# A change to a kernel

A Trainium2 kernel in Tile. Each change is traced through the code before it is run; then its result is given, and at the end why.

## The inputs

From the reference program:

~~~python
D_MODEL = 1024
BATCH = 1
SEQ = 512
DEPTH = 2
MIX_WIDTH = D_MODEL
ATTN_HEADS = 8
ATTN_HEAD_DIM = 64
ATTN_DIM = ATTN_HEADS * ATTN_HEAD_DIM
CONV_DIM = D_MODEL // 4
CONV_WIDTH = 3
POOL_WINDOWS = (2, 4, 8, 16)
N_POOL_GROUPS = len(POOL_WINDOWS)
POOL_DIM = D_MODEL // 4
POOL_GD = POOL_DIM // N_POOL_GROUPS
D_FF = 2816
Q_BLOCK = 128
RMS_EPS = 1e-6
SPLIT_SIZES = (ATTN_DIM, ATTN_DIM, ATTN_DIM, CONV_DIM, CONV_DIM, CONV_DIM, POOL_DIM)
IN_PROJ_WIDTH = sum(SPLIT_SIZES)
SPLIT_POINTS = tuple(int(v) for v in np.cumsum(SPLIT_SIZES)[:-1])
kernel_name = "hybrid_sbattn_shortconv_pool_macaron"
_drawn_inputs = setup_inputs
def setup_inputs(seed: int = 0) -> dict:
    key = jax.random.key(seed)
    ks = jax.random.split(key, 11)
    f32 = jnp.float32
    x = jax.random.normal(ks[0], (BATCH, SEQ, D_MODEL), f32)
    norm_g = 1.0 + 0.05 * jax.random.normal(ks[1], (DEPTH, 6, D_MODEL), f32)
    ffn_w_gate = jax.random.normal(ks[2], (DEPTH, 2, D_MODEL, D_FF), f32) * D_MODEL ** -0.5
    ffn_w_up = jax.random.normal(ks[3], (DEPTH, 2, D_MODEL, D_FF), f32) * D_MODEL ** -0.5
    ffn_w_down = jax.random.normal(ks[4], (DEPTH, 2, D_FF, D_MODEL), f32) * D_FF ** -0.5
    w_in = jax.random.normal(ks[5], (DEPTH, D_MODEL, IN_PROJ_WIDTH), f32) * D_MODEL ** -0.5
    conv_w = jax.random.normal(ks[6], (DEPTH, CONV_WIDTH, CONV_DIM), f32) * CONV_WIDTH ** -0.5
    pool_w = jax.random.normal(ks[7], (DEPTH, N_POOL_GROUPS, POOL_GD, POOL_GD), f32) * POOL_GD ** -0.5
    pool_scale = 1.0 + 0.05 * jax.random.normal(ks[8], (DEPTH, POOL_DIM), f32)
    w_out = jax.random.normal(ks[9], (DEPTH, MIX_WIDTH, D_MODEL), f32) * MIX_WIDTH ** -0.5
    return {"x": x, "norm_g": norm_g, "ffn_w_gate": ffn_w_gate, "ffn_w_up": ffn_w_up,
            "ffn_w_down": ffn_w_down, "w_in": w_in, "conv_w": conv_w, "pool_w": pool_w,
            "pool_scale": pool_scale, "w_out": w_out}
def setup_inputs(seed=0):
    import zlib
    import numpy as np
    out = dict(_drawn_inputs(seed))
    spreads = {}
    factors = {}
    for name, (base, spread) in spreads.items():
        noise = np.random.default_rng([zlib.crc32(name.encode()), seed]).standard_normal(out[name].shape)
        drawn = base * np.exp(spread * noise) if base else spread * noise
        out[name] = __import__('jax').numpy.asarray(drawn.astype(out[name].dtype))
    for name, factor in factors.items():
        out[name] = (out[name] * factor).astype(out[name].dtype)
    return out
~~~

## The kernel

This version passes the check below.

~~~python
from contextlib import ExitStack
import numpy as np
import concourse.bass as bass
import concourse.tile as tile
from concourse import mybir
from concourse._compat import with_exitstack
F32 = mybir.dt.float32
F32R = mybir.dt.float32r
AF = mybir.ActivationFunctionType
ALU = mybir.AluOpType
PSUM = bass.MemoryType.PSUM
P = 128
T = 512
D = 1024
KB = D // P
DFF = 2816
FB = DFF // P
CHUNKS = (6, 8, 8)
DEPTH = 2
HALF = T // 2
WINDOWS = (2, 4, 8, 16)
PAD = 16
EPS = 1e-6
UNIT = KB * P
TAIL = 4
HEAD = 3
POOL_UNITS = (0, 2, 4, 6)
D_SUMS, D_SCORES, D_VALUES, D_LAST, D_QUERY = 8.0, 3.5, 1.5, 6.0, 3.0
C_ID, C_ONE, C_TRI, C_MASK = 0, P, 2 * P, 3 * P
C_INVW = 4 * P
C_INV16 = C_INVW + 2
C_G = C_INV16 + 2 * PAD
C_CONV = C_G + DEPTH * 6 * KB
C_PSC = C_CONV + DEPTH * 2 * 3
C_END = C_PSC + DEPTH * 2
IN_ORDER = (0, 4, 14, 16, 1, 5, 12, 18, 2, 6, 19, 15, 3, 7, 17, 13)
def _units():
    out = []
    for l in range(DEPTH):
        for half in range(2):
            k0 = 0
            for c, n in enumerate(CHUNKS):
                for j in range(k0, k0 + n):
                    out.append(("gate", l, half, j, KB))
                    out.append(("up", l, half, j, KB))
                for n0 in range(KB):
                    out.append(("down", l, half, (k0, n, n0), n))
                k0 += n
            if half == 0:
                for i in range(4):
                    out.append(("v", l, 0, i, KB))
                for j in IN_ORDER:
                    out.append(("in", l, 0, j, KB))
                for n0 in range(KB):
                    out.append(("out", l, 0, n0, KB))
    return out
UNITS = _units()
ON_POOL = {i + j for i, u in enumerate(UNITS)
           if (u[0] == "gate" and u[3] == 0) or (u[0] == "v" and u[3] == 0) for j in POOL_UNITS}
@with_exitstack
def trunk_kernel(ctx: ExitStack, tc: tile.TileContext, xt: bass.AP, wu: bass.AP,
                 consts: bass.AP, poolw: bass.AP, out: bass.AP):
    nc = tc.nc
    cpool = ctx.enter_context(tc.tile_pool(name="cpool", bufs=1))
    wpool = ctx.enter_context(tc.tile_pool(name="wpool", bufs=1))
    apool = ctx.enter_context(tc.tile_pool(name="apool", bufs=1))
    ppool = ctx.enter_context(tc.tile_pool(name="ppool", bufs=1, space=PSUM))
    RAW, HL = 2, 6
    def f32(ap):
        return ap.bitcast(F32)
    raws, ready = {}, {}
    def load(i):
        n = UNITS[i][4] * P
        t = wpool.tile([P, UNIT], F32, tag="raw", bufs=RAW, name=f"raw{i}")
        nc.sync.dma_start(out=t[:, :n], in_=wu[i, :, :n])
        raws[i] = t
    def split(i):
        n = UNITS[i][4] * P
        raw = raws.pop(i)
        h = wpool.tile([P, UNIT], F32R, tag="wh", bufs=HL, name=f"wh{i}")
        lo = wpool.tile([P, UNIT], F32R, tag="wl", bufs=HL, name=f"wl{i}")
        nc.scalar.copy(h[:, :n], raw[:, :n])
        if i in ON_POOL:
            for o in range(0, n, n // 2):
                s = slice(o, o + n // 2)
                nc.gpsimd.tensor_tensor(lo[:, s], raw[:, s], f32(h[:, s]), op=ALU.subtract)
        else:
            nc.vector.tensor_tensor(lo[:, :n], raw[:, :n], f32(h[:, :n]), op=ALU.subtract)
        ready[i] = (h, lo)
    st = {"loaded": 0, "split": 0, "used": 0}
    def ahead(n_split):
        while st["split"] < min(len(UNITS), st["used"] + n_split):
            while st["loaded"] < min(len(UNITS), st["split"] + RAW):
                load(st["loaded"])
                st["loaded"] += 1
            split(st["split"])
            st["split"] += 1
    def take():
        ahead(HL - 1)
        i = st["used"]
        st["used"] += 1
        return ready.pop(i)
    cst = cpool.tile([P, C_END], F32, name="cst")
    nc.scalar.dma_start(out=cst, in_=consts)
    pw = cpool.tile([P, DEPTH * 2 * P], F32, name="pw")
    nc.scalar.dma_start(out=pw, in_=poolw)
    ident = cst[:, C_ID:C_ID + P]
    ones = cst[:, C_ONE:C_ONE + P]
    mask = cst[:, C_MASK:C_MASK + P]
    ntri = cpool.tile([P, P], F32R, name="ntri")
    none_ = cpool.tile([P, P], F32R, name="none_")
    nc.vector.tensor_copy(ntri, cst[:, C_TRI:C_TRI + P])
    nc.vector.tensor_scalar(none_, ones, -1.0, 0.0, op0=ALU.mult, op1=ALU.add)
    expo = cpool.tile([P, 2], F32, name="expo")
    nc.vector.memset(expo, -0.5)
    def gain(l, i, c):
        o = C_G + (l * 6 + i) * KB + c
        return cst[:, o:o + 1]
    x = cpool.tile([P, KB, T], F32, name="x")
    hH = [cpool.tile([P, T], F32R, name=f"hH{c}") for c in range(KB)]
    hL = [cpool.tile([P, T], F32R, name=f"hL{c}") for c in range(KB)]
    cnt = [0]
    def uid(s):
        cnt[0] += 1
        return f"{s}_{cnt[0]}"
    def tmp(shape=(P, T), dt=F32, tag="t", bufs=5):
        return apool.tile(list(shape), dt, tag=tag, bufs=bufs, name=uid(tag))
    def bank(tag="d", bufs=3):
        return ppool.tile([P, 512], F32, tag=tag, bufs=bufs, name=uid("ps" + tag))
    line = {"now": 0.0, "last": None}
    tasks, flags, waiting = [], set(), {}
    def after(later, earlier, why):
        tc.add_manual_dep(later.ins, earlier.ins.name,
                          mybir.DependencyInfo(mybir.DependencyClass.NoSync, mybir.DependencyReason.DATA),
                          reason=why)
    def mm(dst, w, r, start, stop, us=None):
        ins = nc.tensor.matmul(dst, w, r, start=start, stop=stop, skip_group_check=True)
        if line["last"] is not None:
            after(ins, line["last"], "order")
        line["last"] = ins
        line["now"] += max(0.108, r.shape[-1] * 0.00042) if us is None else us
    def step(task):
        try:
            task[0] = line["now"] + next(task[1])
        except StopIteration:
            tasks.remove(task)
    def poll():
        while True:
            due = [t for t in tasks if t[0] <= line["now"]]
            if not due:
                return
            step(min(due, key=lambda t: t[0]))
    def side(gen, delay):
        tasks.append([line["now"] + delay, gen])
    def need(flag):
        while flag not in flags:
            step(min(tasks, key=lambda t: t[0]))
    def done(flag):
        flags.add(flag)
        for f_ in waiting.pop(flag, ()):
            f_()
    def when(flag, f_):
        if flag in flags:
            f_()
        else:
            waiting.setdefault(flag, []).append(f_)
    def mm3(dst, wH, wL, rH, rL, start, stop):
        mm(dst, wH, rH, start, False)
        mm(dst, wH, rL, False, False)
        mm(dst, wL, rH, False, stop)
    def unit(dst, w, srcH, srcL, ts, kbs=range(KB), n=KB):
        wH, wL = w
        for kb in kbs:
            s = slice(kb * P, (kb + 1) * P)
            mm3(dst[:, ts], wH[:, s], wL[:, s], srcH[kb][:, ts], srcL[kb][:, ts],
                kb == 0, kb == n - 1)
            poll()
    def unit2(dsts, ws, srcH, srcL, ts):
        for kb in range(KB):
            s = slice(kb * P, (kb + 1) * P)
            for dst, (wH, wL) in zip(dsts, ws):
                mm3(dst[:, ts], wH[:, s], wL[:, s], srcH[kb][:, ts], srcL[kb][:, ts],
                    kb == 0, kb == KB - 1)
            poll()
    def load_set(i):
        ins = nc.scalar.add_instruction(mybir.InstLoadActFuncSet(
            name=nc.get_next_instruction_name(), act_func_set_id=i, engine=mybir.EngineType.Activation))
        if last_fn:
            after(ins, last_fn[-1], "activation table")
        last_load[:] = [ins]
    last_load, last_fn = [], []
    def fn(out_, in_, f_, **kw):
        ins = nc.scalar.activation(out_, in_, f_, **kw)
        if last_load:
            after(ins, last_load[0], "activation table")
        last_fn[:] = [ins]
    HS = (slice(0, HALF), slice(HALF, T))
    ALLT = slice(0, T)
    def new_sum():
        return tmp((P, HALF), tag="ss", bufs=4)
    def add_squares(ss, src, cs, hfs, eng):
        n, ts = len(cs), slice(hfs[0] * HALF, (hfs[-1] + 1) * HALF)
        q = tmp((P, n, len(hfs) * HALF), tag="pL", bufs=4)
        nc.scalar.activation(q, src[:, cs[0]:cs[-1] + 1, ts], AF.Square)
        for j, hf in enumerate(hfs):
            for i, c in enumerate(cs):
                qq = q[:, i, j * HALF:(j + 1) * HALF]
                if c == 0:
                    eng.tensor_copy(ss[hf], qq)
                else:
                    eng.tensor_tensor(ss[hf], ss[hf], qq, op=ALU.add)
    def rstd(ss, factor):
        ps = bank("s", 1)
        for b in range(2):
            mm(ps[:, b:b + 1], ss[:, b * P:(b + 1) * P], ones[:, 0:1], True, True, 0.22)
        ms = tmp((P, 2), tag="ms", bufs=4)
        nc.vector.tensor_scalar(ms, ps[:, 0:2], 1.0 / D, EPS, op0=ALU.mult, op1=ALU.add)
        r = tmp((P, 2), tag="r", bufs=4)
        nc.gpsimd.tensor_tensor(r, ms, expo, op=ALU.pow)
        dg = tmp((P, HALF), tag="pH", bufs=4)
        for b in range(2):
            nc.vector.tensor_scalar(dg[:, b * P:(b + 1) * P], ident, r[:, b:b + 1], factor,
                                    op0=ALU.mult, op1=ALU.mult)
        yield 2.2
        rb = bank("s", 1)
        mm(rb[:, :HALF], ones, dg, True, True, 0.43)
        return r, rb[:, :HALF]
    def prenorm_blocks(l, gi, c, hf, ss):
        ts = HS[hf]
        for k in (c, c + 1):
            g = gain(l, gi, k)
            nc.scalar.activation(hH[k][:, ts], x[:, k, ts], AF.Identity, scale=g)
            nc.vector.scalar_tensor_tensor(hL[k][:, ts], x[:, k, ts], g, f32(hH[k][:, ts]),
                                           op0=ALU.mult, op1=ALU.subtract)
        add_squares({hf: ss}, x, (c, c + 1), (hf,), nc.gpsimd if c < KB - 2 else nc.vector)
    def pre_rstd(key, ss, hf, rbs, rs):
        rs[hf], rb = yield from rstd(ss, 1.0)
        nc.vector.tensor_copy(rbs[:, HS[hf]], rb)
        done((key, "r", hf))
    def boundary(key, l, post, pre, factor, f, fss, hf, rbs, rs):
        ts = HS[hf]
        _, rb = yield from rstd(fss[hf], factor)
        ss = new_sum() if pre is not None else None
        for c in range(0, KB, 2):
            t = tmp((P, 2, HALF), tag="pH", bufs=4)
            for k in range(2):
                nc.vector.scalar_tensor_tensor(t[:, k, :], f[:, c + k, ts], gain(l, post, c + k), rb,
                                               op0=ALU.mult, op1=ALU.mult)
            if pre is not None:
                nc.vector.tensor_tensor(x[:, c:c + 2, ts], x[:, c:c + 2, ts], t, op=ALU.add)
                prenorm_blocks(pre[0], pre[1], c, hf, ss)
            else:
                eng = nc.vector if c % 4 else nc.gpsimd
                eng.tensor_tensor(x[:, c:c + 2, ts], x[:, c:c + 2, ts], t, op=ALU.add)
                nc.sync.dma_start(out=out[:, c:c + 2, ts], in_=x[:, c:c + 2, ts])
        done((key, "h", hf))
        if pre is not None:
            yield 9.5
            yield from pre_rstd(key, ss, hf, rbs, rs)
    def new_rbs():
        return tmp((P, T), tag="rb", bufs=2)
    def ffn(key, rbs, finish):
        f = apool.tile([P, KB, T], F32, tag="f", bufs=1, name=uid("f"))
        def evac(pg, pu, ts, hid):
            n = ts.stop - ts.start
            g = tmp()
            u = tmp()
            nc.vector.tensor_tensor(g[:, :n], pg[:, ts], rbs[:, ts], op=ALU.mult)
            nc.vector.tensor_tensor(u[:, :n], pu[:, ts], rbs[:, ts], op=ALU.mult)
            fn(g[:, :n], g[:, :n], AF.Silu)
            nc.vector.tensor_tensor(u[:, :n], g[:, :n], u[:, :n], op=ALU.mult)
            nc.scalar.copy(hid[0][:, ts], u[:, :n])
            nc.gpsimd.tensor_tensor(hid[1][:, ts], u[:, :n], f32(hid[0][:, ts]), op=ALU.subtract)
        def new_hid():
            return (apool.tile([P, T], F32R, tag="hidH", bufs=8, name=uid("hidH")),
                    apool.tile([P, T], F32R, tag="hidL", bufs=8, name=uid("hidL")))
        for c, n in enumerate(CHUNKS):
            hid = [new_hid() for _ in range(n)]
            j = 0
            if c == 0:
                ws = [(take(), take()) for _ in range(HEAD)]
                for hf in range(2):
                    need((key, "h", hf))
                    for (wg, wup), hd in zip(ws, hid):
                        pg, pu = bank("z", 4), bank("z", 4)
                        unit2((pg, pu), (wg, wup), hH, hL, HS[hf])
                        when((key, "r", hf), lambda a=(pg, pu, HS[hf], hd): evac(*a))
                    need((key, "r", hf))
                j = HEAD
            while j < n:
                wg, wup = take(), take()
                pg, pu = bank("z", 4), bank("z", 4)
                unit(pg, wg, hH, hL, ALLT)
                unit(pu, wup, hH, hL, ALLT)
                evac(pg, pu, ALLT, hid[j])
                j += 1
            hidH = [h[0] for h in hid]
            hidL = [h[1] for h in hid]
            last = c == len(CHUNKS) - 1
            def store(n0, ps, ts):
                if c == 0:
                    nc.scalar.copy(f[:, n0, ts], ps[:, ts])
                else:
                    nc.vector.tensor_tensor(f[:, n0, ts], f[:, n0, ts], ps[:, ts], op=ALU.add)
            if last:
                return project_out(f, hidH, hidL, n, store, finish)
            dense_out(range(KB), hidH, hidL, n, store)
    def dense_out(n0s, srcH, srcL, n, store, early=2, flag=None):
        first = []
        for i, n0 in enumerate(n0s):
            w = take()
            ps = bank()
            if i < early:
                unit(ps, w, srcH, srcL, ALLT, range(n - 1), n)
                first.append((n0, w, ps))
                if i < early - 1:
                    continue
                if flag is not None:
                    need(flag)
                for n0, w, ps in first:
                    unit(ps, w, srcH, srcL, ALLT, (n - 1,), n)
                    store(n0, ps, ALLT)
            else:
                unit(ps, w, srcH, srcL, ALLT, range(n), n)
                store(n0, ps, ALLT)
    def project_out(f, srcH, srcL, n, store, finish, **kw):
        fss = [new_sum() for _ in range(2)]
        def keep(n0, ps, ts):
            store(n0, ps, ts)
            add_squares(fss, f, (n0,), (0, 1), nc.gpsimd)
        dense_out(range(KB - TAIL), srcH, srcL, n, keep, **kw)
        ws = [take() for _ in range(TAIL)]
        for hf in range(2):
            for i in range(TAIL):
                n0 = KB - TAIL + i
                ps = bank()
                unit(ps, ws[i], srcH, srcL, HS[hf], range(n), n)
                store(n0, ps, HS[hf])
                add_squares(fss, f, (n0,), (hf,), nc.gpsimd if i < TAIL - 2 else nc.vector)
            side(finish(f, fss, hf), 2.0)
    def to_parts(dstH, dstL, src):
        nc.scalar.copy(dstH, src)
        nc.vector.tensor_tensor(dstL, src, f32(dstH), op=ALU.subtract)
    LAY = {(0, 0): (0, 0, 0, 256), (1, 0): (0, 256, 128, 128),
           (0, 1): (1, 0, 256, 256), (1, 1): (1, 256, 256, 256),
           (2, 1): (2, 0, 256, 256), (3, 1): (2, 256, 384, 128)}
    WIDTH = (384, 512, 384)
    TILES = (0, 2, 1)
    class Head:
        def __init__(self, qk, vs, p, e, mix):
            self.qk, self.vs, self.p, self.mix = qk, vs, p, mix
            self.rows = slice(e * 64, e * 64 + 64)
            self.z, self.sp, self.a = {}, {}, {}
        def scores(self):
            qH, qL, kH, kL = self.qk
            for ti in TILES:
                z = self.z[ti] = bank("z", 4)
                first = True
                for (kb, _), (tt, col, q0, n) in LAY.items():
                    if tt != ti:
                        continue
                    ks = slice(kb * P, (kb + 1) * P)
                    qs = slice(q0, q0 + n)
                    for i, (kk, qq) in enumerate(((kH, qH), (kH, qL), (kL, qH))):
                        mm(z[:, col:col + n], kk[self.rows, ks], qq[self.rows, qs], first, i == 2)
                        first = False
                n = WIDTH[ti]
                t = tmp()
                nc.scalar.activation(t[:, :n], z[:, :n], AF.Abs)
                fn(t[:, :n], t[:, :n], AF.Exp, scale=-1.0)
                fn(t[:, :n], t[:, :n], AF.Ln, bias=1.0)
                nc.vector.scalar_tensor_tensor(t[:, :n], z[:, :n], 0.0, t[:, :n],
                                               op0=ALU.max, op1=ALU.add)
                if ti != 1:
                    for col in (0, 256):
                        nc.vector.tensor_tensor(t[:, col:col + P], t[:, col:col + P], mask, op=ALU.mult)
                self.sp[ti] = self.parts(t, n)
        def parts(self, t, n):
            hi = tmp(dt=F32R, tag="pH", bufs=4)
            lo = tmp(dt=F32R, tag="pL", bufs=4)
            to_parts(hi[:, :n], lo[:, :n], t[:, :n])
            return hi, lo
        def sums(self):
            for ti in TILES:
                z = self.z[ti]
                for (kb, qh), (tt, col, q0, n) in LAY.items():
                    if tt != ti:
                        continue
                    todo = [(ntri, tt, col, col, n)]
                    for (k2, qh2), (t2, col2, q2, n2) in LAY.items():
                        if qh2 == qh and k2 > kb:
                            todo.append((none_, t2, col2, col + q2 - q0, n2))
                    for m, t2, c2, o, n2 in todo:
                        for part in self.sp[t2]:
                            mm(z[:, o:o + n2], m, part[:, c2:c2 + n2], False, True)
                n = WIDTH[ti]
                t = tmp()
                fn(t[:, :n], z[:, :n], AF.Exp)
                if ti != 1:
                    for col in (0, 256):
                        nc.vector.scalar_tensor_tensor(t[:, col:col + P], t[:, col:col + P], 2.0, mask,
                                                       op0=ALU.min, op1=ALU.mult)
                self.a[ti] = self.parts(t, n)
        def values(self):
            o = bank("z", 4)
            first = True
            ps = slice(self.p * P, (self.p + 1) * P)
            for (kb, _), (ti, col, q0, n) in LAY.items():
                vH, vL = self.vs[kb]
                aH, aL = self.a[ti]
                for vv, aa in ((vH, aH), (vL, aH), (vH, aL)):
                    mm(o[:, q0:q0 + n], vv[:, ps], aa[:, col:col + n], first, True)
                    first = False
            to_parts(self.mix[0][self.rows, :], self.mix[1][self.rows, :], o[self.rows, :])
    def mixer(key, l, rbs, finish, rs):
        mix = [(apool.tile([P, T], F32R, tag="hidH", bufs=8, name=uid("mixH")),
                apool.tile([P, T], F32R, tag="hidL", bufs=8, name=uid("mixL"))) for _ in range(KB)]
        vs = []
        vv = apool.tile([P, 8, T], F32R, tag="f", bufs=1, name=uid("v"))
        def values(wv, tb):
            ps = bank("z", 4)
            ts = slice(tb * P, (tb + 1) * P)
            for kb in range(KB):
                wH, wL = wv[kb // 2]
                cs = slice((kb % 2) * 512, (kb % 2) * 512 + 512)
                for i, (hh, ww) in enumerate(((hH, wH), (hH, wL), (hL, wH))):
                    mm(ps, hh[kb][:, ts], ww[:, cs], kb == 0 and i == 0, kb == KB - 1 and i == 2)
                poll()
            vs.append((vv[:, 2 * tb, :], vv[:, 2 * tb + 1, :]))
            def evac():
                vH, vL = vs[tb]
                r = rs[tb // 2][:, tb % 2:tb % 2 + 1]
                nc.scalar.activation(vH, ps, AF.Identity, scale=r)
                nc.vector.scalar_tensor_tensor(vL, ps, r, f32(vH), op0=ALU.mult, op1=ALU.subtract)
            when((key, "r", tb // 2), evac)
        def project():
            w = take()
            ps = bank()
            unit(ps, w, hH, hL, ALLT)
            return ps
        def query_out(p, factor, ps):
            t = tmp()
            nc.vector.scalar_tensor_tensor(t, ps, factor, rbs, op0=ALU.mult, op1=ALU.mult)
            a = tmp(dt=F32R, tag="qk", bufs=4)
            b = tmp(dt=F32R, tag="qk", bufs=4)
            to_parts(a, b, t)
            qk.setdefault(p, []).extend((a, b))
            ready[p] = line["now"] + D_QUERY
        def query(p, factor):
            query_out(p, factor, project())
        def conv_c(b):
            ps = project()
            cv[b] = tmp(tag="c", bufs=2)
            nc.vector.tensor_tensor(cv[b], ps, rbs, op=ALU.mult)
        def conv_h(b):
            ps = project()
            u = cv[b]
            t = tmp()
            nc.vector.tensor_tensor(t, ps, rbs, op=ALU.mult)
            nc.gpsimd.tensor_tensor(u, u, t, op=ALU.mult)
            o = C_CONV + (l * 2 + b) * 3
            y = cv[b] = tmp(tag="c", bufs=2)
            nc.vector.tensor_scalar(y, u, cst[:, o + 2:o + 3], None, op0=ALU.mult)
            for i in (1, 2):
                nc.vector.scalar_tensor_tensor(y[:, i:], u[:, :T - i], cst[:, o + 2 - i:o + 3 - i], y[:, i:],
                                               op0=ALU.mult, op1=ALU.add)
        def conv_b(b):
            ps = project()
            t = tmp()
            nc.vector.tensor_tensor(t, ps, rbs, op=ALU.mult)
            nc.gpsimd.tensor_tensor(t, t, cv[b], op=ALU.mult)
            to_parts(*mix[4 + b], t)
        def pool(b):
            ps = project()
            p_ = tmp(tag="c", bufs=2)
            nc.vector.tensor_tensor(p_, ps, rbs, op=ALU.mult)
            w0, w1 = WINDOWS[2 * b], WINDOWS[2 * b + 1]
            s = p_
            w = 1
            while w < w1:
                rows = slice(0, P) if 2 * w <= w0 else slice(64, P)
                s2 = tmp()
                if 2 * w > w0:
                    nc.gpsimd.tensor_copy(s2[0:64, :], s[0:64, :])
                nc.gpsimd.tensor_copy(s2[rows, :w], s[rows, :w])
                nc.gpsimd.tensor_tensor(s2[rows, w:], s[rows, w:], s[rows, :T - w], op=ALU.add)
                s = s2
                w *= 2
            d = pd[b] = tmp(tag="c", bufs=2)
            nc.vector.scalar_tensor_tensor(d, s, cst[:, C_INVW + b:C_INVW + b + 1], p_,
                                           op0=ALU.mult, op1=ALU.subtract)
            i16 = cst[:, C_INV16 + b * PAD:C_INV16 + (b + 1) * PAD]
            nc.vector.tensor_tensor(d[:, :PAD], s[:, :PAD], i16, op=ALU.mult)
            nc.vector.tensor_tensor(d[:, :PAD], d[:, :PAD], p_[:, :PAD], op=ALU.subtract)
        def pool_map(b):
            ps = bank()
            o = (l * 2 + b) * P
            mm(ps, pw[:, o:o + P], pd[b], True, True, 0.86)
            sc = cst[:, C_PSC + l * 2 + b:C_PSC + l * 2 + b + 1]
            mH, mL = mix[6 + b]
            nc.scalar.activation(mH, ps, AF.Identity, scale=sc)
            nc.vector.scalar_tensor_tensor(mL, ps, sc, f32(mH), op0=ALU.mult, op1=ALU.subtract)
        qk, cv, pd, ready = {}, {}, {}, {}
        def attention():
            prev = None
            for h in range(8):
                head = Head(qk[h // 2], vs, h // 2, h % 2, mix[h // 2])
                head.scores()
                done((key, "scores", h))
                gap = D_SUMS
                if prev is not None:
                    yield D_VALUES
                    prev.values()
                    gap -= D_VALUES + 1.6
                yield gap
                head.sums()
                if h < 7:
                    yield D_SCORES
                    if h % 2:
                        p = (h + 1) // 2
                        while p not in qk or len(qk[p]) < 4:
                            yield 1.0
                        yield ready[p] - line["now"]
                prev = head
            yield D_LAST
            prev.values()
            done((key, "mix"))
        wv = [take() for _ in range(4)]
        wq = [take() for _ in range(2)]
        pq = [bank() for _ in range(2)]
        for hf in range(2):
            need((key, "h", hf))
            values(wv, 2 * hf)
            values(wv, 2 * hf + 1)
            for w, ps in zip(wq, pq):
                unit(ps, w, hH, hL, HS[hf])
            need((key, "r", hf))
        query_out(0, 0.125, pq[0])
        query_out(0, 1.0, pq[1])
        load_set(6)
        side(attention(), D_QUERY)
        work = [
            lambda: conv_c(0), lambda: conv_h(0),
            lambda: query(1, 0.125), lambda: query(1, 1.0),
            lambda: conv_b(0), lambda: pool(0),
            lambda: query(2, 0.125), lambda: query(2, 1.0),
            lambda: (pool_map(0), pool(1)), lambda: conv_c(1),
            lambda: query(3, 0.125), lambda: query(3, 1.0),
            lambda: conv_h(1), lambda: (pool_map(1), conv_b(1)),
        ]
        for w in work:
            w()
        blocks = (4, 5, 6, 7, 0, 1, 2, 3)
        f = apool.tile([P, KB, T], F32, tag="f", bufs=1, name=uid("m"))
        def store(n0, ps, ts):
            nc.vector.tensor_copy(f[:, n0, ts], ps[:, ts])
        project_out(f, [mix[i][0] for i in blocks], [mix[i][1] for i in blocks], KB, store, finish,
                    early=3, flag=(key, "mix"))
        load_set(18)
    for hf in range(2):
        for c in range(0, KB, 2):
            nc.scalar.dma_start(out=x[:, c:c + 2, HS[hf]], in_=xt[:, c:c + 2, HS[hf]])
    rbs = new_rbs()
    rs = {}
    for hf in range(2):
        ss = new_sum()
        for c in range(0, KB, 2):
            prenorm_blocks(0, 0, c, hf, ss)
        done((0, "h", hf))
        side(pre_rstd(0, ss, hf, rbs, rs), 5.0 * (hf + 1))
    norms = [(l, i) for l in range(DEPTH) for i in (0, 2, 4)]
    for n, (l, i) in enumerate(norms):
        nrbs, nrs = new_rbs(), {}
        pre = norms[n + 1] if n + 1 < len(norms) else None
        def finish(f, fss, hf):
            return boundary(n + 1, l, i + 1, pre, 1.0 if i == 2 else 0.5, f, fss, hf, nrbs, nrs)
        if i == 2:
            mixer(n, l, rbs, finish, rs)
        else:
            ffn(n, rbs, finish)
        rbs, rs = nrbs, nrs
    while tasks:
        step(min(tasks, key=lambda t: t[0]))
def _tiles(w):
    k, n = w.shape
    return w.reshape(k // P, P, n // P, P).transpose(2, 1, 0, 3).reshape(n // P, P, (k // P) * P)
def _pack_units(ffn_w_gate, ffn_w_up, ffn_w_down, w_in, w_out):
    wu = np.zeros((len(UNITS), P, UNIT), np.float32)
    col = np.concatenate([np.asarray([4, 5, 6, 7, 0, 1, 2, 3])])
    gates = {(l, h): _tiles(ffn_w_gate[l, h]) for l in range(DEPTH) for h in range(2)}
    ups = {(l, h): _tiles(ffn_w_up[l, h]) for l in range(DEPTH) for h in range(2)}
    ins = {l: _tiles(w_in[l]) for l in range(DEPTH)}
    outs = {l: _tiles(w_out[l].reshape(KB, P, D)[col].reshape(D, D)) for l in range(DEPTH)}
    for i, (kind, l, half, j, n) in enumerate(UNITS):
        if kind == "gate":
            wu[i] = gates[l, half][j]
        elif kind == "up":
            wu[i] = ups[l, half][j]
        elif kind == "down":
            k0, nk, n0 = j
            w = ffn_w_down[l, half][k0 * P:(k0 + nk) * P, n0 * P:(n0 + 1) * P]
            wu[i, :, :nk * P] = w.reshape(nk, P, P).transpose(1, 0, 2).reshape(P, nk * P)
        elif kind == "in":
            wu[i] = ins[l][j]
        elif kind == "v":
            w = w_in[l][j * 2 * P:(j + 1) * 2 * P, D:D + 512]
            wu[i] = w.reshape(2, P, 512).transpose(1, 0, 2).reshape(P, 1024)
        elif kind == "out":
            wu[i] = outs[l][j]
    return wu
def _pack_consts(norm_g, conv_w, pool_scale):
    c = np.zeros((P, C_END), np.float32)
    i = np.arange(P)
    c[:, C_ID:C_ID + P] = np.eye(P)
    c[:, C_ONE:C_ONE + P] = 1.0
    c[:, C_TRI:C_TRI + P] = np.where(i[:, None] >= i[None, :], -1.0, 0.0)
    c[:, C_MASK:C_MASK + P] = np.where(i[:, None] < i[None, :], 1.0, 0.0)
    for b in range(2):
        for g in range(2):
            w = WINDOWS[2 * b + g]
            rows = slice(g * 64, g * 64 + 64)
            c[rows, C_INVW + b] = 1.0 / w
            c[rows, C_INV16 + b * PAD:C_INV16 + (b + 1) * PAD] = 1.0 / np.minimum(np.arange(1, PAD + 1), w)
    c[:, C_G:C_G + DEPTH * 6 * KB] = norm_g.reshape(DEPTH * 6 * KB, P).T
    c[:, C_CONV:C_CONV + DEPTH * 6] = conv_w.reshape(DEPTH, 3, 2, P).transpose(3, 0, 2, 1).reshape(P, DEPTH * 6)
    c[:, C_PSC:C_PSC + DEPTH * 2] = pool_scale.reshape(DEPTH * 2, P).T
    return c
def _pack_poolw(pool_w):
    w = np.zeros((P, DEPTH, 2, P), np.float32)
    for l in range(DEPTH):
        for g in range(4):
            r = (g % 2) * 64
            w[r:r + 64, l, g // 2, r:r + 64] = pool_w[l, g]
    return w.reshape(P, DEPTH * 2 * P)
def kernel(x, norm_g, ffn_w_gate, ffn_w_up, ffn_w_down, w_in, conv_w, pool_w, pool_scale, w_out):
    import concourse.bacc as _bacc
    from concourse.bass_utils import run_bass_kernel_spmd as _run
    arrays = {
        "in_xt_dram": np.ascontiguousarray(np.asarray(x)[0].reshape(T, KB, P).transpose(2, 1, 0)),
        "in_w_dram": _pack_units(*(np.asarray(w) for w in (ffn_w_gate, ffn_w_up, ffn_w_down, w_in, w_out))),
        "in_consts_dram": _pack_consts(np.asarray(norm_g), np.asarray(conv_w), np.asarray(pool_scale)),
        "in_poolw_dram": _pack_poolw(np.asarray(pool_w)),
    }
    nc = _bacc.Bacc("TRN2", target_bir_lowering=False, num_devices=1)
    args = [nc.dram_tensor(n, a.shape, F32, kind="ExternalInput").ap() for n, a in arrays.items()]
    args.append(nc.dram_tensor("out_0_dram", (P, KB, T), F32, kind="ExternalOutput").ap())
    with tile.TileContext(nc) as tc:
        trunk_kernel(tc, *args)
    r = _run(nc, [arrays], core_ids=[0])
    got = np.asarray(r.results[0]["out_0_dram"])
    return np.ascontiguousarray(got.transpose(2, 1, 0)).reshape(1, T, D)
~~~

## The check

Each version is built for the chip and then run in the instruction-level simulator with its race detector on. The run must end, and the outputs must be finite and agree with the reference within bounds. A version can fail by a data race, a semaphore race, a deadlock, NaN or inf, wrong values, a read of memory that it has not written, or a refusal by the build. The simulator fills memory that was never written with NaN and refuses most reads of bytes that still belong to an earlier tile. Tile gives a tile its slot at its first write; tiles of one tag take their slots in the order in which the code first writes them, while other ready work may be reordered; a deadlock over slots is found when the kernel is built.

## Change 1, to the kernel above

~~~diff
--- before.py
+++ after.py
@@ -22,7 +22,7 @@
 PAD = 16
 EPS = 1e-6
 UNIT = KB * P
-TAIL = 4
+TAIL = 6
 HEAD = 3
 POOL_UNITS = (0, 2, 4, 6)
 D_SUMS, D_SCORES, D_VALUES, D_LAST, D_QUERY = 8.0, 3.5, 1.5, 6.0, 3.0
@@ -222,9 +222,9 @@
             nc.vector.tensor_scalar(dg[:, b * P:(b + 1) * P], ident, r[:, b:b + 1], factor,
                                     op0=ALU.mult, op1=ALU.mult)
         yield 2.2
-        rb = bank("s", 1)
-        mm(rb[:, :HALF], ones, dg, True, True, 0.43)
-        return r, rb[:, :HALF]
+        ps = bank("s", 1)
+        mm(ps[:, :HALF], ones, dg, True, True, 0.43)
+        return r, ps[:, :HALF]
     def prenorm_blocks(l, gi, c, hf, ss):
         ts = HS[hf]
         for k in (c, c + 1):
@@ -239,7 +239,9 @@
         done((key, "r", hf))
     def boundary(key, l, post, pre, factor, f, fss, hf, rbs, rs):
         ts = HS[hf]
-        _, rb = yield from rstd(fss[hf], factor)
+        _, ps = yield from rstd(fss[hf], factor)
+        rb = tmp((P, HALF), tag="rbf", bufs=2)
+        nc.scalar.copy(rb, ps)
         ss = new_sum() if pre is not None else None
         for c in range(0, KB, 2):
             t = tmp((P, 2, HALF), tag="pH", bufs=4)
@@ -306,7 +308,7 @@
                 return project_out(f, hidH, hidL, n, store, finish)
             dense_out(range(KB), hidH, hidL, n, store)
     def dense_out(n0s, srcH, srcL, n, store, early=2, flag=None):
-        first = []
+        early, first = min(early, len(n0s)), []
         for i, n0 in enumerate(n0s):
             w = take()
             ps = bank()
~~~

### Trace

1. The diff, hunk by hunk.
 - `TAIL = 6`: `project_out` runs `dense_out` on `range(2)` and holds six weight units (tags `wh`, `wl`) over both halves. `d` banks, `add_squares` engines and emission times follow.
 - `rstd`: the second `s` bank is renamed from `rb` to `ps`.
 - `boundary`: new SBUF tile `rb`, tag `rbf`, `[128, 256]` fp32, two slots, filled from PSUM by `nc.scalar.copy(rb, ps)`.
 - `dense_out`: `early` is clamped to `len(n0s)`.

2. Does `dense_out` still finish every block? `n0s` is `range(2)` and has a length. FFN: `early = 2`. Mixer: `min(3, 2) = 2`. At i=0 the unit covers kb 0..6 and continues; at i=1 `i < early - 1` is 1 < 1, false, so `need(flag)` runs and the loop over `first` finishes and stores n0 = 0 and 1. The tail stores n0 = 2..7 for each half. All eight blocks are covered, and the non-tail calls keep `early = 2` with length 8.

3. Are the square sums initialised? `keep` calls `add_squares(fss, f, (0,), (0, 1), ...)`, and `c == 0` does `tensor_copy` into both halves. Blocks 2..5 add on GpSimd and 6, 7 on Vector (`i < TAIL - 2` is i < 4). Every operand there is in SBUF. The eight adds per half are complete.

4. Do six held units deadlock six slots? Let the tail units be u..u+5. Each `take` splits up to used+5, so the last splits through u+9 before any tail matmul is written. Writes of u+6..u+9 wait for u..u+3, released after their half-1 matmuls. Nothing in the tail reads u+6 or later. On `raw`, at most two loads wait behind a blocked split, and the output DMAs on that queue come only in the final phase, where no units remain. The blocked `scalar.copy` splits precede the tail's ACT work in code, but only their tag's order is fixed; other ready ACT work may pass them. No wait leads back, so no cycle.

5. Is `rb` written before it is read, and legal? `mm(ps[:, :HALF], ones, dg, ...)` writes all 256 columns; ACT copies all 256 into `rb`; Vector then reads `rb` as in1 of `scalar_tensor_tensor`. ScalarE may read PSUM by the Trainium skill's PSUM page, and the write goes to SBUF. The two Vector tensor inputs, `f` and `rb`, both start at partition 0, as does the gain scalar, so the skill's different-quadrant hang does not apply. `ps` exists by `yield from`. `pre_rstd` unpacks its own `rb`. The copy is fp32 to fp32, and Tile tracks both accesses.

6. Does the single `s` bank cycle? Each first bank is consumed by `tensor_scalar` in the same step, and each second one by `tensor_copy` or the new ACT copy in the same step. Every next use follows its releasing reader in code.

7. Space, in bytes per partition.
 - `cpool`: 2656 + 2048 + 512 + 512 + 32 + 16384·3 = 54912.
 - `wpool`: 8192 + 24576·2 = 57344.
 - `apool`: t 10240, pH 8192, pL 8192, ss 4096, ms and r 256, rb 4096, f 16384, hidH and hidL 32768, qk 8192, c 4096, rbf 2048; sum 98560.
 Total 210816. The SBUF page gives about 208 KiB = 212992 usable. 2176 bytes remain; the figure is approximate, so a small risk stays. PSUM is 3 + 4 + 1 = 8 banks, unchanged.

8. Emission times move. The half-1 tail is 6·24 matmuls at 0.108 = 15.6 µs, plus norm matmuls, about 16.9. Half 0's boundary steps fall near 2.0, 4.6 and 14.6, and the final row-broadcast near 17.2. So `pre_rstd` for half 0 begins inside the half-1 tail, before half 1's boundary at about 18.9. Can its matmul block PE for ever? It needs `ss`, made from `x`, half 0 of `f` and `q` tiles all written earlier in code. The writes of `hH` half 0 wait for older readers already on PE. `dg` (tag `pH`) is read by a matmul emitted 2.2 later; half 1's boundary takes its `pH` tiles after that, because `step` picks the smallest time. The `r` order becomes b0, p0, b1, p1, within four slots; `nrbs` takes the slot of the norm before the current one, whose readers are past.

9. Can the mixer's `vv` (tag `f`, one slot) now be first written before half 1's boundary reads the old `f`? `values(wv, 0)` lasts 24·0.215 = 5.2 µs, so `(key, "r", 0)` may be set during it and `evac` issued near the half-1 reads of `f`. If it comes first in code, `vv` waits for those reads. They need `fss[1]`, the `s` matmuls and the ACT copy. The PE work ahead of them uses two of four `z` banks and `d` banks, none waiting for `vv`; `values(wv, 2)` comes only after `need((key, "h", 1))`. The wait resolves.

10. Does the mixer's output projection read `mix` too early? Block order is 4..7, 0..3. The first unit reads mix 0, 1, 2 at kb 4..6. From attention's start on, no mixer time before this changes relative to that start: attention starts after both `r` flags, and its delays are relative to `line["now"]`. The second unit's first seven blocks also fall at the same times as before. Mix 3 (kb 7) is read only after `need(flag)`, now one unit earlier; it steps attention to `done((key, "mix"))` before any read of mix 3. The `q` tiles in `pL` still follow all attention parts.

11. Activation tables: the new copy is outside `fn`, but the ScalarE page says copy is in every set, so its place among loads is harmless.

12. Weighing: no fault was met. The riskiest new access is ACT's read of the `s` bank into `rbf`, closed by the full 256-column matmul before it and Tile's tracking. The six held units close because the tail reads none of the later splits. The remaining doubt is the 2176-byte margin. The forecast is a pass.

Verdict before the run: it passes the check (chance of passing: 84 in 100).

### Result

The version passed the check.

## Why change 1 passed

A near version read memory that it had not written, or went out of bounds:

~~~text
RuntimeError: Attempt to read data for sbuf tensor ss_512_4822 (id: 671) accessed memory that's potentially conflicting with
  - ss_184_2449 (line 127, id: 334)
~~~

From that version to this one:

~~~diff
--- before.py
+++ after.py
@@ -309,5 +309,5 @@
             dense_out(range(KB), hidH, hidL, n, store)
     def dense_out(n0s, srcH, srcL, n, store, early=2, flag=None):
-        first = []
+        early, first = min(early, len(n0s)), []
         for i, n0 in enumerate(n0s):
             w = take()
~~~

`TAIL = 6` makes `dense_out(range(KB - TAIL), ...)` a list of two blocks, while the mixer still passes `early=3`. Finishing happens only once `if i < early - 1:` is false.

With `early` 3 and i = 0, 1 that test is always true, so both units stop after kb 0..6. The loop ends without `need(flag)`, the kb 7 matmuls or `store`. `keep` is then never called, so `add_squares` never reaches `if c == 0: eng.tensor_copy(ss[hf], qq)`. The tail's `eng.tensor_tensor(ss[hf], ss[hf], qq, op=ALU.add)` would read a sum nobody wrote.

The near version's run shows this: the read of `ss_512_4822` met bytes of `ss_184_2449`, an older tile of tag `ss`, which has four slots. That the tile is a mixer sum is likely; the message gives no call, but the FFN's `early` of 2 finishes at i = 1.

`early, first = min(early, len(n0s)), []` gives 2, so block 1 triggers the flag, both last matmul groups, both stores and the copy that seeds each half. The deciding rule, from the code and the message: a sum must be written, here by its copy, before its first add, and the simulator refuses most reads of bytes that still belong to an earlier tile. With `TAIL = 4` the list had four blocks, so `early=3` finished at i = 2.

On a chip. No chip run of this version is shown, and a pass in the simulator leaves that open.

The trace in hindsight. The forecast was right. Step 2 decided it, by running the clamped loop over two blocks, for `early` of 2 and of 3; step 3 supplied the seed by `c == 0`. Neither ran the unclamped loop, where blocks 0 and 1 are never finished. 
Step 4 is false in "at most two loads wait behind a blocked split": with splits written through u+9, loads reach u+10; u+6 and u+7 can fill the two `raw` slots, so three, u+8, u+9 and u+10, wait. No cycle follows from that. Step 3's "eight adds per half" are one copy and seven adds. Step 8 adds each step's own matmuls to the next delay, but `task[0] = line["now"] + next(task[1])` reads the time before the step runs; with the polls counted, the last row-broadcast of half 0 falls near 16.5, inside the half-1 tail, and half 1's boundary near 19.3. The order of the `r` tiles that it names still holds. 
The pass settles, for the check, the doubts on the 2176-byte margin, the six held units and the `vv` wait.

To carry over. When a constant shortens a list that a loop walks, check that every count compared with the loop index, here `early` at each caller, still lets the finishing branch run, since that branch also writes the first value of the sums.
